# Encoder block: differential and windowed attention, gated merge, SwiGLU feed-forward

A Trainium2 kernel in Tile, and a series of changes to it. Each change is traced through the code, then its result is given.

The kernel normalises x and the meta tokens, transposes them into hi/lo pairs `hT_hi` and `hT_lo`, and projects 128-column slices of `w_in` with three matmul terms per product. Branch B (`attend_b`) runs windowed attention with sinks from SBUF tiles `kb`, `vb` and `qb`; branch A stores Q, K and V per head in DRAM and reloads them with `load_a`. In branch A, generators for scores, transposes, values and gate projections are interleaved by the string `SLOTS` under a manual order for the PE. Gates, branch outputs, the output projection and the feed-forward network follow, with the final norm stored tile by tile. Tile supplies the semaphores, and each tag's slots bound how far the engines run ahead.

## The inputs

The reference program's inputs, by name, type and shape:

~~~text
x: float32 [1, 1024, 1024]
meta_tokens: float32 [16, 1024]
norm_mix: float32 [1, 1024]
w_in: float32 [1, 1024, 4352]
lambda_q1: float32 [1, 64]
lambda_k1: float32 [1, 64]
lambda_q2: float32 [1, 64]
lambda_k2: float32 [1, 64]
subln_gain: float32 [1, 128]
sink_logits: float32 [1, 8]
w_branch_a: float32 [1, 512, 1024]
w_branch_b: float32 [1, 512, 1024]
w_out: float32 [1, 1024, 1024]
norm_ffn: float32 [1, 1024]
w_ff_gate: float32 [1, 1024, 2816]
w_ff_up: float32 [1, 1024, 2816]
w_ff_down: float32 [1, 2816, 1024]
norm_final: float32 [1024]
~~~

## The kernel

This version passes the check below.

~~~python
from contextlib import ExitStack
from itertools import chain
import concourse.bass as bass
import concourse.tile as tile
from concourse import mybir
from concourse.masks import make_identity
from concourse._compat import with_exitstack
F32 = mybir.dt.float32
F32R = mybir.dt.float32r
I32 = mybir.dt.int32
AF = mybir.ActivationFunctionType
ALU = mybir.AluOpType
AX = mybir.AxisListType
PSUM = bass.MemoryType.PSUM
DRAM = bass.MemoryType.DRAM
P = 128
S = 1024
D = 1024
NM = 16
L = S + NM
DC = D // P
NT = S // P
HD = 64
AH = 4
BH = 8
BG = 2
FF = 2816
NF = FF // P
EPS = 1e-6
LAMBDA_INIT = 0.2
FAR = 1e32
S_BUFS = (2, 2)
AT_BUFS = 2
QK_BUFS = 3
G_BUFS = 2
W_BUFS = 2
X_BUFS = 2
GT_BUFS = 4
WB_BUFS = 3
RAW_BUFS = 2
SC = 5
PP2 = 2
SLOTS = "sgsgsngsgsgstntnt"
T_LAG = 1
N_WAIT = 3
HOLD = 36
G_HEAD = 6
G_FIRST = 18
V_AT = 2
LAG = 2
E_STEPS = 1
GROUP = 2
O_POOL = (0, 2, 4)
SCHED = dict(schedule_with_timeline_sim=True)
C_QA, C_KA, C_VA, C_QB, C_KB, C_VB, C_GA, C_GB = 0, 512, 1024, 1536, 2048, 2176, 2304, 3328
@with_exitstack
def encoder_block(ctx: ExitStack, tc: tile.TileContext, x, meta, norm_mix, w_in, lq1, lk1, lq2, lk2,
                  subln, sink, w_ba, w_bb, w_o, norm_ffn, w_g, w_u, w_d, norm_final, out):
    nc = tc.nc
    x = x[0]
    out = out[0]
    w_in, w_ba, w_bb, w_o = w_in[0], w_ba[0], w_bb[0], w_o[0]
    w_g, w_u, w_d = w_g[0], w_u[0], w_d[0]
    def f32(ap):
        return ap.bitcast(F32)
    def pool(name, side="left", space=None, bufs=1):
        kw = {} if space is None else {"space": space}
        if space is not DRAM:
            kw["reuse_waits"] = "tile"
        cm = tc.tile_pool(name=name, bufs=bufs, side=side, **kw)
        p = cm.__enter__()
        return p, lambda: cm.__exit__(None, None, None)
    const, close_const = pool("const")
    small, close_small = pool("small", bufs=4)
    dram, close_dram = pool("dram", space=DRAM)
    def bank(p, tag, name, bufs):
        return p.tile([P, 512], F32, tag=tag, name=name, bufs=bufs)
    qa_d = [dram.tile([2, P, S], F32, name=f"qa_d{h}") for h in range(AH)]
    ka_d = [dram.tile([2, P, L], F32, name=f"ka_d{h}") for h in range(AH)]
    va_d = [dram.tile([P, 2, 9, P], F32, name=f"va_d{h}") for h in range(AH)]
    g_d = [dram.tile([P, S], F32, name=f"g_d{i}") for i in range(16)]
    ya_d = [dram.tile([P, S], F32, name=f"ya_d{h}") for h in range(4)]
    yb_d = [dram.tile([P, S], F32, name=f"yb_d{h}") for h in range(4)]
    ident = const.tile([P, P], F32, name="ident")
    make_identity(nc, ident)
    ones = const.tile([P, 1], F32, name="ones")
    nc.gpsimd.memset(ones, 1.0)
    neg_half = const.tile([P, 4], F32, name="neg_half")
    nc.gpsimd.memset(neg_half, -0.5)
    def split(hi, lo, src, lo_eng):
        nc.scalar.activation(hi, src, AF.Copy)
        lo_eng.tensor_tensor(lo, src, f32(hi), ALU.subtract)
    def rstd_of(ss, n, parts, name):
        r = small.tile([P, 1], F32, tag="rstd", name=name)
        nc.gpsimd.tensor_scalar(r[:parts], ss, 1.0 / n, EPS, ALU.mult, ALU.add)
        nc.gpsimd.tensor_tensor(r[:parts], r[:parts], neg_half[:parts, 0:1], ALU.pow)
        return r
    def row(p, src, n, name):
        t = p.tile([P, n], F32, name=name, bufs=1)
        nc.sync.dma_start(t, src.broadcast_to([P, n]))
        return t
    def normed(p, src, parts, gain, name, tag="xn", bufs=2):
        xn = p.tile([P, D], F32, tag=tag, name=f"xn_{name}", bufs=bufs)
        ss = small.tile([P, 1], F32, tag="ss", name=f"ss_{name}")
        nc.scalar.activation(xn[:parts], src, AF.Square, accum_out=ss[:parts])
        r = rstd_of(ss[:parts], D, parts, f"rstd_{name}")
        nc.vector.scalar_tensor_tensor(xn[:parts], src, r[:parts], gain[:parts], ALU.mult, ALU.mult)
        return xn
    def transposed(pp, xn, parts, hi, lo, at, name):
        for b in range(2):
            pt = pp(f"ptn_{name}_{b}").rearrange("p (c t) -> p c t", c=4)
            for c in range(4):
                k = 4 * b + c
                nc.tensor.transpose(pt[:, c, :parts], xn[:parts, k * P:(k + 1) * P], ident[:parts, :parts])
            h = hi[:, 4 * b:4 * b + 4, at:at + parts]
            nc.scalar.activation(h, pt[:, :, :parts], AF.Copy)
            nc.vector.tensor_tensor(lo[:, 4 * b:4 * b + 4, at:at + parts], pt[:, :, :parts], f32(h), ALU.subtract)
    acon, close_acon = pool("acon", "right")
    hpool, close_hpool = pool("hpool", "right")
    wpool, close_wpool = pool("wpool", "right")
    stage, close_stage = pool("stage", "right")
    psum2 = None
    psum1, close_psum1 = pool("psum1", space=PSUM)
    def pp_bank(name):
        return bank(psum1, "pp", name, 3 if psum1 is not psum2 else PP2)
    hT_hi = hpool.tile([P, DC, L], F32R, name="hT_hi")
    hT_lo = hpool.tile([P, DC, L], F32R, name="hT_lo")
    Q_CHUNKS = [(0, 512), (512, 512)]
    A_CHUNKS = [(0, 352), (352, 352), (704, 336)]
    KB_CHUNKS = [(0, 256), (256, 256), (512, 256), (768, 272)]
    QB_CHUNKS = [(0, 256), (256, 256), (512, 256), (768, 256)]
    K_CHUNKS = [(0, 384), (384, 384), (768, 272)]
    queue = []
    def prep(col, name, p=None):
        w = wpool.tile([P, DC, P], F32, tag="w", name=f"w_{name}", bufs=2)
        nc.sync.dma_start(w, w_in[:, col:col + P].rearrange("(c p) n -> p c n", p=P))
        p, bufs = (p, 1) if p else (wpool, W_BUFS)
        wh = p.tile([P, DC, P], F32R, tag="wh", name=f"wh_{name}", bufs=bufs)
        wl = p.tile([P, DC, P], F32R, tag="wl", name=f"wl_{name}", bufs=bufs)
        split(wh, wl, w, nc.gpsimd)
        return wh, wl
    order = [C_KB, C_QB, C_VB]
    for h in range(AH):
        order += [C_QA + h * P, C_VA + h * P, C_KA + h * P]
        if h == 1:
            order += [C_QB + 2 * P, C_QB + 3 * P]
    order += [C_GB + i * P for i in range(8)] + [C_GA + i * P for i in range(8)]
    prepped = {}
    def ensure(n):
        while order and len(prepped) < n:
            col = order.pop(0)
            prepped[col] = prep(col, f"c{col}")
    turning_v = []
    def project_steps(col, chunks, name, evac):
        wh, wl = prepped.pop(col)
        terms = [(wh, hT_hi), (wh, hT_lo), (wl, hT_hi)]
        for at, n in chunks:
            ps = pp_bank(f"pp_{name}_{at}")
            for c in range(DC):
                for i, (a, b) in enumerate(terms):
                    nc.tensor.matmul(ps[:, :n], a[:, c, :], b[:, c, at:at + n],
                                     start=(c == 0 and i == 0), stop=(c == DC - 1 and i == 2))
                if c == DC - 1:
                    evac(ps[:, :n], at, n)
                yield
    def project(col, chunks, name, evac):
        ensure(1)
        for i, _ in enumerate(project_steps(col, chunks, name, evac)):
            if i % DC == V_AT and turning_v:
                next(turning_v[0], None)
        ensure(W_BUFS - 1)
    def evac_split(scale, consume):
        def run(ps, at, n):
            st = stage.tile([P, 2, 512], F32R, tag="qk", name="qk_stage", bufs=QK_BUFS)
            hi, lo = st[:, 0, :n], st[:, 1, :n]
            if scale is None:
                nc.scalar.activation(hi, ps, AF.Copy)
                nc.vector.tensor_tensor(lo, ps, f32(hi), ALU.subtract)
            else:
                nc.scalar.activation(hi, ps, AF.Copy, scale=scale)
                nc.vector.scalar_tensor_tensor(lo, ps, scale, f32(hi), ALU.mult, ALU.subtract)
            consume(f32(st), at, n)
        return run
    def project_v(col, name, evac):
        vt = bpool.tile([P, L + NM], F32, tag="vt", name=f"vt_{name}", bufs=1)
        project(col, K_CHUNKS, name, lambda ps, at, n: nc.scalar.copy(vt[:, at:at + n], ps))
        nc.vector.tensor_copy(vt[:, L:L + NM], vt[:, S:L])
        def turn():
            for b in range(3):
                nb = 4 if b < 2 else 1
                kp = P if b < 2 else 2 * NM
                pt = pp_bank(f"pv_{name}_{b}").rearrange("p (c t) -> p c t", c=4)
                for i in range(nb):
                    k = 4 * b + i
                    nc.tensor.transpose(pt[:kp, i, :], vt[:, k * P:k * P + kp], ident)
                evac(pt[:kp, :nb, :], 4 * b, nb, kp)
                yield
        turning_v[:] = [turn()]
    def flush_v():
        for g in turning_v:
            for _ in g:
                pass
    bpool, close_bpool = pool("bpool")
    kb = [bpool.tile([P, 2, NT, 144], F32R, name=f"kb{g}") for g in range(BG)]
    vb = [bpool.tile([P, 9, P], F32R, name=f"vb{g}") for g in range(BG)]
    def kb_consume(st, at, n):
        b0, nb = at // P, n // P
        for g in range(BG):
            rows = slice(64 * g, 64 * g + 64)
            for hl in range(2):
                for var, dst in ((0, slice(64 * hl, 64 * hl + 64)), (1, slice(64 - 64 * hl, 128 - 64 * hl))):
                    nc.sync.dma_start(f32(kb[g])[dst, var, b0:b0 + nb, 0:P],
                                      st[rows, hl, :nb * P].rearrange("p (b k) -> p b k", k=P))
                    if n % P:
                        nc.sync.dma_start(f32(kb[g])[dst, var, :, P:144],
                                          st[rows, hl, nb * P:n].unsqueeze(1).broadcast_to([64, NT, NM]))
    def vb_evac(pt, k0, nb, kp):
        for g in range(BG):
            src = pt[:, :, 64 * g:64 * g + 64]
            hi = vb[g][:kp, k0:k0 + nb, 0:64]
            lo = vb[g][:kp, k0:k0 + nb, 64:128]
            nc.scalar.activation(hi, src, AF.Copy)
            nc.vector.tensor_tensor(lo, src, f32(hi), ALU.subtract)
    def new_qb(g):
        return bpool.tile([P, 4, S], F32R, tag="qb", name=f"qb{g}", bufs=1)
    def qb_steps(g, qb, jj):
        j = 2 * g + jj
        def consume(st, at, n):
            for par in range(2):
                for hl in range(2):
                    nc.sync.dma_start(f32(qb)[64 * hl:64 * hl + 64, 2 * jj + par, at:at + n],
                                      st[64 * par:64 * par + 64, hl, :n])
        return project_steps(C_QB + j * P, QB_CHUNKS if j < 2 else Q_CHUNKS, f"qb{j}", evac_split(qbs[:, j:j + 1], consume))
    def project_qb(g, qb):
        for jj in range(2):
            ensure(1)
            for _ in qb_steps(g, qb, jj):
                pass
            ensure(W_BUFS - 1)
    def attend_b(g, t, qb):
        nm = f"{g}_{t}"
        b0, b1 = max(t - 1, 0), min(t + 2, NT)
        nb = b1 - b0
        W = nb * 144
        j0 = b0 - t + 1
        tb = tbx[:, j0:j0 + nb, :].rearrange("p j k -> p (j k)")
        st = bpool.tile([P, 4, 432], F32, tag="bs", name=f"bs_{nm}", bufs=2)
        mn = small.tile([P, 4], F32, tag="bmn", name=f"bmn_{nm}")
        dn = small.tile([P, 4], F32, tag="bdn", name=f"bdn_{nm}")
        es = small.tile([P, 4], F32, tag="bes", name=f"bes_{nm}")
        hs = slice(4 * g, 4 * g + 4)
        for r in range(4):
            ps = bank(psum1, "bs", f"bps_{nm}_{r}", 2)
            for v in range(2):
                nc.tensor.matmul(ps[:, :W], qb[:, r, t * P:(t + 1) * P],
                                 kb[g][:, v, b0:b1, :].rearrange("p b k -> p (b k)"), start=(v == 0), stop=(v == 1))
            nc.vector.tensor_tensor_reduce(st[:, r, :W], ps[:, :W], tb, 2.0 ** -(4 * g + r + 1), nsink[:, 4 * g + r:4 * g + r + 1],
                                           ALU.add, ALU.min, mn[:, r:r + 1])
        nc.vector.tensor_tensor(es, mn, sinkb[:, hs], ALU.add)
        for r in range(4):
            nc.scalar.activation(st[:, r, :W], st[:, r, :W], AF.Exp, bias=mn[:, r:r + 1], scale=-1.0,
                                 accum_out=dn[:, r:r + 1])
        nc.scalar.activation(es, es, AF.Exp)
        nc.vector.tensor_tensor(dn, dn, es, ALU.add)
        nc.vector.reciprocal(dn, dn)
        for r in range(4):
            nc.gpsimd.tensor_scalar(st[:, r, :W], st[:, r, :W], dn[:, r:r + 1], 1.0, ALU.mult, ALU.mult)
        md = bpool.tile([P, 4, 2 * NM], F32, tag="bmd", name=f"bmd_{nm}", bufs=2)
        own = (t - b0) * 144 + P
        nc.gpsimd.tensor_copy(md.rearrange("p r (a k) -> p r a k", a=2),
                              st[:, :, own:own + NM].unsqueeze(2).broadcast_to([P, 4, 2, NM]))
        def finish():
            py = bank(psum1, "by", f"bpy_{nm}", 1)
            blocks = [(k, P, (k - b0) * 144) for k in range(b0, b1)] + [(8, 2 * NM, (t - b0) * 144 + P)]
            for k, kp, o in blocks:
                pt = bank(psum1, "bt", f"bpt_{nm}_{k}", 2).rearrange("p (r t) -> p r t", r=4)
                for r in range(4):
                    nc.tensor.transpose(pt[:kp, r, :], st[:, r, o:o + P] if k < 8 else md[:, r], ident)
                tr = bpool.tile([P, 2, 4, P], F32R, tag="btr", name=f"btr_{nm}_{k}", bufs=4)
                nc.scalar.activation(tr[:kp, 0], pt[:kp], AF.Copy)
                lo = tr[:, 1] if k < 8 else tr[:NM, 0]
                nc.vector.tensor_tensor(lo, pt[:lo.shape[0]], f32(tr[:lo.shape[0], 0]), ALU.subtract)
                for hl in range(2 if k < 8 else 1):
                    nc.tensor.matmul(py, vb[g][:kp, k, :], tr[:kp, hl].rearrange("p r t -> p (r t)"),
                                     start=(k == b0 and hl == 0), stop=(k == 8))
            y1 = bpool.tile([64, 512], F32, tag="by1", name=f"by1_{nm}", bufs=2)
            nc.scalar.copy(y1, py[64:128])
            nc.vector.tensor_tensor(y1, py[0:64], y1, ALU.add)
            for jj in range(2):
                for par in range(2):
                    r = 2 * jj + par
                    nc.sync.dma_start(yb_d[2 * g + jj][64 * par:64 * par + 64, t * P:(t + 1) * P],
                                      y1[:, r * P:(r + 1) * P])
        return finish
    qb = new_qb(0)
    qbs = acon.tile([P, 4], F32, name="qbs")
    for j in range(4):
        nc.gpsimd.memset(qbs[0:64, j:j + 1], -(2.0 ** (2 * j - 2)))
        nc.gpsimd.memset(qbs[64:128, j:j + 1], -(2.0 ** (2 * j - 1)))
    gmix = bpool.tile([P, D], F32, tag="bys", name="gmix", bufs=1)
    xts, xns, done, early = {}, {}, [], []
    def load_x(t):
        xts[t] = bpool.tile([P, D], F32, tag="btr", name=f"x_{t}", bufs=4)
        if t < NT:
            nc.sync.dma_start(xts[t], x[t * P:(t + 1) * P, :])
        else:
            nc.sync.dma_start(xts[t][:NM], meta)
    def norm_x(t):
        parts = P if t < NT else NM
        i = len(done)
        done.append(t)
        tag, bufs = ("vt", 1) if i % 3 == 2 else ("bs", 2)
        xns[t] = normed(bpool, xts.pop(t)[:parts], parts, gmix, f"a{t}", tag=tag, bufs=bufs)
    def turn_x(t):
        parts = P if t < NT else NM
        transposed(lambda name: bank(psum1, "bt", name, 2), xns.pop(t), parts, hT_hi, hT_lo, t * P, f"a{t}")
    def advance(n):
        while n > 0 and early:
            g, left = early[0]
            next(g)
            n -= 1
            if left == 1:
                early.pop(0)
            else:
                early[0] = (g, left - 1)
    load_x(0)
    nc.sync.dma_start(gmix, norm_mix.broadcast_to([P, D]))
    load_x(1)
    ensure(1)
    norm_x(0)
    load_x(2)
    norm_x(1)
    turn_x(0)
    ensure(2)
    load_x(3)
    norm_x(2)
    turn_x(1)
    p_kb = project_steps(C_KB, KB_CHUNKS, "kb", evac_split(None, kb_consume))
    p_q0 = qb_steps(0, qb, 0)
    p_q1 = qb_steps(0, qb, 1)
    prepped[C_QB + P] = prep(C_QB + P, "qbx", bpool)
    early += [(p_kb, DC), (p_q0, DC), (p_q1, DC)]
    advance(E_STEPS)
    load_x(NT)
    norm_x(3)
    turn_x(2)
    advance(E_STEPS)
    load_x(4)
    norm_x(4)
    turn_x(3)
    early += [(p_kb, DC), (p_q0, DC), (p_q1, DC)]
    advance(E_STEPS)
    load_x(5)
    norm_x(NT)
    norm_x(5)
    turn_x(4)
    advance(E_STEPS)
    load_x(6)
    norm_x(6)
    turn_x(NT)
    turn_x(5)
    early += [(p_kb, DC), (p_q0, DC), (p_q1, DC)]
    advance(E_STEPS)
    load_x(7)
    norm_x(7)
    turn_x(6)
    advance(E_STEPS)
    turn_x(7)
    early += [(p_kb, DC), (p_q0, DC), (p_q1, DC)]
    advance(100)
    dist = acon.tile([P, 1920], F32, name="dist")
    tbx = acon.tile([P, 3, 144], F32, name="tbx")
    for i in range(2):
        cols = slice(960 * i, 960 * i + 960)
        it = bpool.tile([P, 960], I32, tag="btr", name=f"it{i}", bufs=4)
        nc.gpsimd.iota(it, [[-1, 960]], base=896 - 960 * i, channel_multiplier=1)
        nc.vector.tensor_copy(dist[:, cols], it)
        neg = bpool.tile([P, 960], F32, tag="btr", name=f"neg{i}", bufs=4)
        nc.vector.tensor_scalar(neg, dist[:, cols], -1.0, None, ALU.mult)
        nc.vector.tensor_tensor(dist[:, cols], dist[:, cols], neg, ALU.max)
    far = bpool.tile([P, 384], F32, tag="btr", name="far", bufs=4)
    win = dist[:, 768:1152]
    nc.vector.tensor_scalar(far, win, 128.5, FAR, ALU.is_gt, ALU.mult)
    nc.vector.tensor_tensor(tbx[:, :, 0:P], win.rearrange("p (j k) -> p j k", j=3),
                            far.rearrange("p (j k) -> p j k", j=3), ALU.max)
    for j in range(3):
        nc.gpsimd.memset(tbx[:, j, P:144], 0.0 if j == 1 else FAR)
    no_dist = acon.tile([P, NM], F32, name="no_dist")
    nc.gpsimd.memset(no_dist, 0.0)
    far_a = acon.tile([P, 1], F32, name="far_a")
    nc.gpsimd.memset(far_a, 3e38)
    gsub = acon.tile([P, 1], F32, name="gsub")
    nc.sync.dma_start(gsub, subln.rearrange("o p -> p o"), allow_slow_non_contiguous=True)
    nc.vector.tensor_scalar(gsub, gsub, 1.0 - LAMBDA_INIT, None, ALU.mult)
    sinkb = acon.tile([P, BH], F32, name="sinkb")
    nc.sync.dma_start(sinkb, sink.broadcast_to([P, BH]))
    nsink = acon.tile([P, BH], F32, name="nsink")
    nc.vector.tensor_scalar(nsink, sinkb, -1.0, None, ALU.mult)
    neglam = acon.tile([P, 1], F32, name="neglam")
    lam_in = bpool.tile([P, 4, HD], F32, tag="by1", name="lam_in", bufs=2)
    for i, v in enumerate((lq1, lk1, lq2, lk2)):
        nc.sync.dma_start(lam_in[:, i, :], v.broadcast_to([P, HD]))
    lam_p = bpool.tile([P, 2, HD], F32, tag="bys", name="lam_p", bufs=1)
    nc.vector.tensor_tensor(lam_p, lam_in[:, 0::2, :], lam_in[:, 1::2, :], ALU.mult)
    lam_s = acon.tile([P, 2], F32, name="lam_s")
    nc.vector.tensor_reduce(lam_s, lam_p, AX.X, ALU.add)
    nc.scalar.activation(lam_s, lam_s, AF.Exp)
    nc.vector.tensor_scalar(neglam, lam_s[:, 1:2], lam_s[:, 0:1], LAMBDA_INIT, ALU.subtract, ALU.subtract)
    project_v(C_VB, "vb", vb_evac)
    flush_v()
    def project_a(h):
        def q_consume(st, at, n):
            for m in range(2):
                nc.sync.dma_start(qa_d[h][m, :, at:at + n].rearrange("(a d) t -> d a t", a=2),
                                  st[64 * m:64 * m + 64, :, :n])
        def k_consume(st, at, n):
            for m in range(2):
                nc.sync.dma_start(ka_d[h][m, :, at:at + n].rearrange("(a d) t -> d a t", a=2),
                                  st[64 * m:64 * m + 64, :, :n])
        def va_evac(pt, k0, nb, kp):
            vs = stage.tile([P, 2, 4, P], F32R, tag="qk", name="va_stage", bufs=QK_BUFS)
            hi, lo = vs[:kp, 0, :nb, :], vs[:kp, 1, :nb, :]
            nc.scalar.activation(hi, pt, AF.Copy)
            nc.vector.tensor_tensor(lo, pt, f32(hi), ALU.subtract)
            nc.sync.dma_start(va_d[h][:kp, :, k0:k0 + nb, :], f32(vs)[:kp, :, :nb, :])
        project(C_QA + h * P, Q_CHUNKS, f"qa{h}", evac_split(-(2.0 ** (2 * h - 1)), q_consume))
        project_v(C_VA + h * P, f"va{h}", va_evac)
        project(C_KA + h * P, K_CHUNKS, f"ka{h}", evac_split(None, k_consume))
    def units_b(g, qb):
        pending = None
        for t in range(NT):
            nxt = attend_b(g, t, qb)
            if pending:
                pending()
            pending = nxt
        pending()
    units_b(0, qb)
    project_a(0)
    project_a(1)
    qb = new_qb(1)
    project_qb(1, qb)
    units_b(1, qb)
    project_a(2)
    project_a(3)
    flush_v()
    close_bpool()
    close_psum1()
    def branch_w(p, o, src, nme):
        w = p.tile([P, 4, P], F32, tag="w", name=f"wbr{nme}_{o}", bufs=2)
        nc.sync.dma_start(w, src[:, o * P:(o + 1) * P].rearrange("(c p) n -> p c n", p=P))
        wh = p.tile([P, 2, 4, P], F32R, tag="wh", name=f"wbh{nme}_{o}", bufs=WB_BUFS)
        split(wh[:, 0], wh[:, 1], w, nc.gpsimd)
        return wh
    def branch_mm(ps, w, src, tk):
        for j in range(4):
            for n, (a, b) in enumerate(((0, 0), (0, 1), (1, 0))):
                nc.tensor.matmul(ps, w[:, a, j, :], src[j][:, b, tk],
                                 start=(j == 0 and n == 0), stop=(j == 3 and n == 2))
    def gate_steps():
        for i in range(16):
            def g_evac(ps, at, n, i=i):
                st = gstage.tile([P, 512], F32, tag="g", name="gate_stage", bufs=G_BUFS)
                nc.scalar.copy(st, ps)
                nc.sync.dma_start(g_d[i][:, at:at + n], st)
            ensure(1)
            col = (C_GB if i < 8 else C_GA) + (i % 8) * P
            for _ in project_steps(col, Q_CHUNKS, f"g{i}", g_evac):
                yield
            ensure(W_BUFS - 1)
    close_stage()
    gstage, close_stage = pool("gstage", "right")
    apool, close_apool = pool("apool")
    psum2, close_psum2 = pool("psum2", space=PSUM)
    psum1 = psum2
    def load_a(h):
        p = apool
        qs, ks = [None, None], [None, None]
        for m in (1, 0):
            q = qs[m] = p.tile([P, S], F32R, tag=f"q{m}", name=f"aq{h}_{m}")
            k = ks[m] = p.tile([P, 2, L], F32R, tag=f"k{m}", name=f"ak{h}_{m}")
            nc.sync.dma_start(f32(q), qa_d[h][m])
            nc.sync.dma_start(f32(k)[:, 0, :], ka_d[h][m])
            for hl in range(2):
                nc.sync.dma_start(f32(k)[64 - 64 * hl:128 - 64 * hl, 1, :], ka_d[h][m, 64 * hl:64 * hl + 64, :])
        v = p.tile([P, 2, 9, P], F32R, tag="v", name=f"av{h}")
        nc.sync.dma_start(f32(v)[:, :, 0:8, :], va_d[h][:, :, 0:8, :])
        nc.sync.dma_start(f32(v)[:2 * NM, 0, 8, :], va_d[h][:2 * NM, 0, 8, :])
        nc.sync.dma_start(f32(v)[2 * NM:3 * NM, 0, 8, :], va_d[h][:NM, 1, 8, :])
        return qs, ks, v
    def scores_a(h, t, ld, s):
        slope = 2.0 ** -(2 * (h + 1))
        qs, ks, _ = ld
        nm = f"{h}_{t}"
        mn = small.tile([P, 2, 4], F32, tag="amn", name=f"amn_{nm}")
        dn = small.tile([P, 2], F32, tag="adn", name=f"adn_{nm}")
        u0 = 896 - t * P
        for m in (1, 0):
            s[m] = apool.tile([P, L + 2 * NM], F32, tag=f"s{m}", name=f"as{m}_{nm}", bufs=S_BUFS[m])
            low = far_a
            for i, (k0, n) in enumerate(A_CHUNKS):
                ps = bank(psum2, "sc", f"aps_{nm}_{m}_{k0}", SC)
                for vv in range(2):
                    nc.tensor.matmul(ps[:, :n], qs[m][:, t * P:(t + 1) * P], ks[m][:, vv, k0:k0 + n],
                                     start=(vv == 0), stop=(vv == 1))
                parts = [(k0, min(k0 + n, S), dist[:, u0 + k0:u0 + min(k0 + n, S)])]
                if k0 + n > S:
                    parts.insert(0, (S, L, no_dist))
                for j, (a, b, far_by) in enumerate(parts):
                    nc.vector.tensor_tensor_reduce(s[m][:, a:b], ps[:, a - k0:b - k0], far_by, slope, low,
                                                   ALU.add, ALU.min, mn[:, m, i + j:i + j + 1])
                    low = mn[:, m, i + j:i + j + 1]
                if i < 2:
                    yield
            nc.scalar.activation(s[m][:, 0:L], s[m][:, 0:L], AF.Exp, bias=low, scale=-1.0, accum_out=dn[:, m:m + 1])
            nc.vector.reciprocal(dn[:, m:m + 1], dn[:, m:m + 1])
            if m:
                nc.gpsimd.tensor_scalar(
                    s[1][:, 0:L], s[1][:, 0:L], dn[:, 1:2], neglam, ALU.mult, ALU.mult)
            yield
        nc.vector.scalar_tensor_tensor(s[0][:, 0:L], s[0][:, 0:L], dn[:, 0:1], s[1][:, 0:L], ALU.mult, ALU.add)
        nc.gpsimd.tensor_copy(s[0][:, L:L + 2 * NM].rearrange("p (a k) -> p a k", a=2),
                              s[0][:, S:L].unsqueeze(1).broadcast_to([P, 2, NM]))
    def transpose_a(h, t, s, at_):
        i = t % 2
        for b in range(3):
            nb = 4 if b < 2 else 1
            kp = P if b < 2 else 3 * NM
            pt = bank(psum2, "sc", f"apt_{h}_{t}_{b}", SC).rearrange("p (k t) -> p k t", k=4)
            for j in range(nb):
                k = 4 * b + j
                nc.tensor.transpose(pt[:kp, j, :], s[:, k * P:k * P + kp], ident)
            hi = at_[:kp, 4 * b:4 * b + nb, 0, i * P:(i + 1) * P]
            lo = at_[:, 4 * b:4 * b + nb, 1, i * P:(i + 1) * P] if b < 2 else hi[:NM]
            nc.scalar.activation(hi, pt[:kp, :nb], AF.Copy)
            nc.vector.tensor_tensor(lo, pt[:lo.shape[0], :nb], f32(hi)[:lo.shape[0]], ALU.subtract)
            yield
    def values_a(h, t, v, at_, py):
        cols = slice(t % 4 // 2 * 256, t % 4 // 2 * 256 + 256)
        for part in range(3):
            for k in range(3 * part, 3 * part + 3):
                kp = P if k < 8 else 3 * NM
                for j, (a, b) in enumerate(((0, 0), (0, 1), (1, 0)) if k < 8 else ((0, 0),)):
                    nc.tensor.matmul(py[:, cols], v[:kp, a, k, :], at_[:kp, k, b, :],
                                     start=(k == 0 and j == 0), stop=(k == 8))
            yield
    def normed_a(h, c, py):
        nm = f"{h}_{c}"
        ysq = apool.tile([P, 512], F32, tag="ysq", name=f"ysq_{nm}", bufs=1)
        nc.scalar.activation(ysq, py, AF.Square)
        yg = apool.tile([P, 512], F32, tag="yg", name=f"yg_{nm}", bufs=2)
        nc.scalar.activation(yg, py, AF.Copy, scale=gsub)
        yield
        pst = bank(psum2, "sc", f"apst_{nm}", SC)
        for i in range(4):
            nc.tensor.matmul(pst[:, i:i + 1], ysq[:, i * P:(i + 1) * P], ones, start=True, stop=True)
        f = small.tile([P, 4], F32, tag="af", name=f"af_{nm}", bufs=2)
        nc.vector.tensor_scalar(f, pst[:, 0:4], 1.0 / P, EPS, ALU.mult, ALU.add)
        nc.gpsimd.tensor_tensor(f, f, neg_half, ALU.pow)
        for _ in range(N_WAIT):
            yield
        pf = bank(psum2, "sc", f"apf_{nm}", SC)
        for i in range(4):
            nc.tensor.transpose(pf[:, i * P:(i + 1) * P], f[:, i:i + 1].broadcast_to([P, P]), ident)
        nc.vector.tensor_tensor(yg, yg, pf, ALU.mult)
        nc.sync.dma_start(ya_d[h][:, c * 512:c * 512 + 512], yg)
        yield
    gates = gate_steps()
    n_gates = [256 - HOLD]
    def fill(n):
        while n > 0 and n_gates[0] > 0:
            n, n_gates[0] = n - 1, n_gates[0] - 1
            next(gates, None)
    acc = [None]
    def turn(done):
        h, t, s, at_, v = done
        yield from transpose_a(h, t, s[0], at_)
    def later(done):
        h, t, s, at_, v = done
        if t % 4 == 1:
            acc[0] = bank(psum2, "acc", f"apy_{h}_{t}", 1)
        yield from values_a(h, t, v, at_, acc[0])
        if t % 4 == 3:
            yield from normed_a(h, t // 4, acc[0])
    order_pe = tc.manual_schedule(engines={mybir.EngineType.PE})
    order_pe.__enter__()
    tiles, turning, tail = [], iter(()), []
    def step_tail():
        while tail and next(tail[0], True):
            tail.pop(0)
    for n in range(AH * NT + T_LAG):
        scoring, turning = iter(()), iter(())
        if n < AH * NT:
            h, t = divmod(n, NT)
            if t == 0:
                ld = load_a(h)
                fill(G_HEAD if h else G_FIRST)
            if t % 2 == 0:
                at_ = apool.tile([P, 9, 2, 256], F32R, tag="at", name=f"at{h}_{t}", bufs=AT_BUFS)
            s = [None, None]
            tiles.append((h, t, s, at_, ld[2]))
            scoring = scores_a(h, t, ld, s)
        if n >= T_LAG:
            turning = turn(tiles[n - T_LAG])
        for what in SLOTS:
            if what == "s":
                next(scoring, None)
            elif what == "t":
                next(turning, None)
            elif what == "n":
                step_tail()
            else:
                fill(1)
        for _ in scoring:
            pass
        for _ in turning:
            pass
        if n >= T_LAG and tiles[n - T_LAG][1] % 2:
            tail.append(later(tiles[n - T_LAG]))
    n_gates[0] += HOLD
    while tail:
        step_tail()
        fill(4)
    order_pe.__exit__(None, None, None)
    close_apool()
    fill(1000)
    ypool, close_ypool = pool("ypool")
    close_psum2()
    close_stage()
    close_wpool()
    close_hpool()
    close_acon()
    psum3, close_psum3 = pool("psum3", space=PSUM)
    def ps_bank(name):
        return bank(psum3, "bank", name, 8)
    ring, close_ring = pool("ring", "right")
    opool, close_opool = pool("opool", "right")
    def ring_tile(name):
        return ring.tile([P, 2, 2, DC, P], F32R, tag="w", name=name, bufs=2)
    wohs = [ring_tile(f"woh_{q}") for q in range(2)]
    tb = ypool.tile([P, DC, S], F32, name="tb")
    ybpool, close_yb = pool("ybpool")
    first_w = [branch_w(ypool, o, w_bb, "b") for o in range(2)]
    def load_y(p, src, nme):
        ys = []
        for j in range(4):
            raw = ypool.tile([P, S], F32, tag="raw", name=f"raw_{nme}{j}", bufs=RAW_BUFS)
            nc.sync.dma_start(raw, src[j])
            ys.append(p.tile([P, 2, S], F32R, name=f"{nme}{j}"))
            split(ys[j][:, 0], ys[j][:, 1], raw, nc.vector)
        return ys
    yb = load_y(ybpool, yb_d, "yb")
    def gated(i, o, half, w, src):
        tk = slice(half * 512, half * 512 + 512)
        gt = ypool.tile([P, 512], F32, tag="gt", name=f"gt_{i}_{o}_{half}", bufs=GT_BUFS)
        nc.sync.dma_start(gt, g_d[8 * i + o][:, tk])
        nc.scalar.activation(gt, gt, AF.Sigmoid)
        ps = ps_bank(f"ppa_{o}_{half}_{i}")
        branch_mm(ps, w, src, tk)
        return gt, ps, tk
    for o in range(DC):
        w = first_w[o] if o < 2 else branch_w(ypool, o, w_bb, "b")
        for half in range(2):
            gt, ps, tk = gated(0, o, half, w, yb)
            nc.vector.tensor_tensor(tb[:, o, tk], gt, ps, ALU.mult)
    close_yb()
    yapool, close_ya = pool("yapool")
    ya = load_y(yapool, ya_d, "ya")
    mpool, close_mpool = pool("mpool", "right")
    mT = mpool.tile([P, DC, 2, S], F32R, name="mT")
    for o in range(DC):
        w = branch_w(ypool, o, w_ba, "a")
        for half in range(2):
            gt, ps, tk = gated(1, o, half, w, ya)
            nc.vector.tensor_tensor(gt, gt, ps, ALU.mult)
            nc.gpsimd.tensor_tensor(gt, gt, tb[:, o, tk], ALU.add)
            split(mT[:, o, 0, tk], mT[:, o, 1, tk], gt, nc.vector)
    wos = []
    def prep_wo(q):
        cols = slice(q * 256, q * 256 + 256)
        wh = (wohs[q] if q < 2 else ring_tile(f"woh_{q}")).rearrange("p a b c n -> p a (b c n)").rearrange("p a (c n) -> p a c n", n=256)
        for c in range(0, DC, 4):
            w = ring.tile([P, 4, 256], F32, tag="xn", name=f"wo_{q}_{c}", bufs=X_BUFS)
            nc.sync.dma_start(w, w_o[c * P:(c + 4) * P, cols].rearrange("(c p) n -> p c n", p=P))
            split(wh[:, 0, c:c + 4], wh[:, 1, c:c + 4], w, nc.gpsimd)
        wos.append(wh)
    prep_wo(0)
    prep_wo(1)
    close_ya()
    close_ypool()
    h2pool, close_h2 = pool("h2pool")
    h2 = h2pool.tile([P, NT, D], F32, name="h2")
    for t in range(NT):
        nc.sync.dma_start(h2[:, t, :], x[t * P:(t + 1) * P, :])
    hnpool, close_hn = pool("hnpool")
    hn_hi = hnpool.tile([P, DC, S], F32R, name="hn_hi")
    hn_lo = hnpool.tile([P, DC, S], F32R, name="hn_lo")
    gffn = row(opool, norm_ffn, D, "gffn")
    def out_proj(t, q):
        ps = ps_bank(f"po_{q}_{t}")
        cols = slice(q * 256, q * 256 + 256)
        tk = slice(t * P, (t + 1) * P)
        for c in range(DC):
            for n, (a, b) in enumerate(((0, 0), (0, 1), (1, 0))):
                nc.tensor.matmul(ps[:, :256], mT[:, c, a, tk], wos[q][:, b, c, :],
                                 start=(c == 0 and n == 0), stop=(c == DC - 1 and n == 2))
        nc.vector.tensor_tensor(h2[:, t, cols], h2[:, t, cols], ps[:, :256], ALU.add)
    for t in range(NT):
        out_proj(t, 0)
    prep_wo(2)
    for t in range(NT):
        out_proj(t, 1)
    prep_wo(3)
    for t in range(NT):
        out_proj(t, 2)
    def prep_ff(f):
        wh = ring_tile(f"wff_{f}")
        for i, src in enumerate((w_g, w_u)):
            w = ring.tile([P, DC, P], F32, tag="xn", name=f"wf{i}_{f}", bufs=X_BUFS)
            nc.sync.dma_start(w, src[:, f * P:(f + 1) * P].rearrange("(c p) n -> p c n", p=P))
            split(wh[:, i, 0], wh[:, i, 1], w, nc.gpsimd)
        return wh
    ahead = prep_ff(0)
    xns = {}
    def turn_f(t):
        transposed(ps_bank, xns.pop(t), P, hn_hi, hn_lo, t * P, f"f{t}")
    order_pe = tc.manual_schedule(engines={mybir.EngineType.PE})
    order_pe.__enter__()
    for t in range(NT):
        out_proj(t, 3)
        if t >= LAG:
            turn_f(t - LAG)
        xns[t] = normed(ring, h2[:, t, :], P, gffn, f"f{t}", bufs=X_BUFS)
    close_mpool()
    close_opool()
    gpool, close_gpool = pool("gpool", "right")
    def prep_down(f):
        wd = gpool.tile([P, D], F32, tag="wd", name=f"wd_{f}", bufs=2)
        nc.sync.dma_start(wd, w_d[f * P:(f + 1) * P, :])
        wdh = gpool.tile([P, 2, D], F32R, tag="wdh", name=f"wdh_{f}", bufs=GROUP + 1)
        split(wdh[:, 0], wdh[:, 1], wd, nc.gpsimd)
        return wdh
    def gate_up(f, ws, act):
        for half in range(2):
            tk = slice(half * 512, half * 512 + 512)
            pgu = [ps_bank(f"pgu_{f}_{half}_{i}") for i in range(2)]
            for i in range(2):
                for c in range(DC):
                    for n, (a, b) in enumerate(((0, hn_hi), (0, hn_lo), (1, hn_hi))):
                        nc.tensor.matmul(pgu[i], ws[:, i, a, c, :], b[:, c, tk],
                                         start=(c == 0 and n == 0), stop=(c == DC - 1 and n == 2))
                if i == 0:
                    yield
            sg = gpool.tile([P, 512], F32, tag="sg", name=f"sg_{f}_{half}", bufs=2)
            nc.scalar.activation(sg, pgu[0], AF.Silu)
            nc.vector.tensor_tensor(sg, sg, pgu[1], ALU.mult)
            split(act[:, 0, tk], act[:, 1, tk], sg, nc.vector)
            yield
    def down(g0, acts, wds, t, after=None):
        tk = slice(t * P, (t + 1) * P)
        last = len(acts) - 1
        for half in range(2):
            cols = slice(half * 512, half * 512 + 512)
            ps = ps_bank(f"pd_{g0}_{t}_{half}")
            for i, (act, wdh) in enumerate(zip(acts, wds)):
                for n, (a, b) in enumerate(((0, 0), (0, 1), (1, 0))):
                    nc.tensor.matmul(ps, act[:, a, tk], wdh[:, b, cols],
                                     start=(i == 0 and n == 0), stop=(i == last and n == 2))
            nc.vector.tensor_tensor(h2[:, t, cols], h2[:, t, cols], ps, ALU.add)
            if after:
                after(half, cols)
    def finish(t):
        p, tag, bufs = (gpool, "wd", 2) if t % 2 else (ring, "xn", X_BUFS)
        o = p.tile([P, D], F32, tag=tag, name=f"o_{t}", bufs=bufs)
        ss = small.tile([P, 2], F32, tag="ss2", name=f"ss_o{t}")
        def square(half, cols):
            nc.scalar.activation(o[:, cols], h2[:, t, cols], AF.Square, accum_out=ss[:, half:half + 1])
        down(g0, acts, wds, t, square)
        r = small.tile([P, 1], F32, tag="rstd", name=f"rstd_o{t}")
        nc.vector.tensor_tensor(r, ss[:, 0:1], ss[:, 1:2], ALU.add)
        nc.vector.tensor_scalar(r, r, 1.0 / D, EPS, ALU.mult, ALU.add)
        nc.gpsimd.tensor_tensor(r, r, neg_half[:, 0:1], ALU.pow)
        if t < NT - 1:
            if t in O_POOL:
                nc.scalar.activation(o, h2[:, t, :], AF.Copy, scale=r)
                nc.gpsimd.tensor_tensor(o, o, nfin, ALU.mult)
            else:
                nc.vector.scalar_tensor_tensor(o, h2[:, t, :], r, nfin, ALU.mult, ALU.mult)
            nc.sync.dma_start(out[t * P:(t + 1) * P, :], o)
        else:
            for i in range(2):
                cols = slice(i * 512, i * 512 + 512)
                nc.vector.scalar_tensor_tensor(o[:, cols], h2[:, t, cols], r, nfin[:, cols], ALU.mult, ALU.mult)
                nc.sync.dma_start(out[t * P:(t + 1) * P, cols], o[:, cols])
    acts, wds, g0 = [], [], 0
    late = list(range(NT - LAG, NT))
    for f in range(NF):
        ws, ahead = ahead, None
        wds.append(prep_down(f))
        acts.append(gpool.tile([P, 2, S], F32R, tag="act", name=f"act_{f}", bufs=GROUP + 1))
        for _ in gate_up(f, ws, acts[-1]):
            if late:
                turn_f(late.pop(0))
        if f == 0:
            order_pe.__exit__(None, None, None)
        if f + 1 < NF:
            ahead = prep_ff(f + 1)
        if len(acts) < GROUP and f + 1 < NF:
            continue
        if f + 1 == NF:
            nfin = row(gpool, norm_final.rearrange("(o n) -> o n", o=1), D, "nfin")
        for t in range(NT):
            if f + 1 < NF:
                down(g0, acts, wds, t)
            else:
                finish(t)
        acts, wds, g0 = [], [], f + 1
    for close in (close_gpool, close_ring, close_hn, close_h2, close_psum3, close_dram, close_small, close_const):
        close()
_INS = ['x', 'meta_tokens', 'norm_mix', 'w_in', 'lambda_q1', 'lambda_k1', 'lambda_q2', 'lambda_k2',
        'subln_gain', 'sink_logits', 'w_branch_a', 'w_branch_b', 'w_out', 'norm_ffn', 'w_ff_gate',
        'w_ff_up', 'w_ff_down', 'norm_final']
_OUTS = [((1, 1024, 1024), 'float32')]
def kernel(**inputs):
    import numpy as _np
    import concourse.bacc as _bacc
    import concourse.tile as _tile
    from concourse import mybir as _mybir
    from concourse.bass_utils import run_bass_kernel_spmd as _run
    nc = _bacc.Bacc("TRN2", target_bir_lowering=False, num_devices=1)
    arrays, args = {}, []
    for name in _INS:
        a = _np.ascontiguousarray(inputs[name])
        arrays[f"in_{name}_dram"] = a
        args.append(nc.dram_tensor(f"in_{name}_dram", a.shape, _mybir.dt.from_np(a.dtype), kind="ExternalInput").ap())
    for i, (shape, dtype) in enumerate(_OUTS):
        dt = _mybir.dt.from_np(_np.dtype(dtype))
        args.append(nc.dram_tensor(f"out_{i}_dram", shape, dt, kind="ExternalOutput").ap())
    with _tile.TileContext(nc, **SCHED) as tc:
        encoder_block(tc, *args)
    r = _run(nc, [arrays], core_ids=[0])
    got = tuple(r.results[0][f"out_{i}_dram"] for i in range(len(_OUTS)))
    return got[0]
~~~

## The check

Each version is built for the chip and then run in the instruction-level simulator with its race detector on. The run must end, and the outputs must be finite and agree with the reference within bounds. A version can fail by a data race (a PSUM bank conflict among them), a semaphore race, a deadlock, NaN or inf, wrong values, a read of memory that it has not written, or a refusal by the build. The simulator fills memory that was never written with NaN and refuses most reads of bytes that still belong to an earlier tile. Tile gives a tile its slot at its first write; tiles of one tag take their slots in the order in which the code first writes them, while other ready work may be reordered; a deadlock over slots is found when the kernel is built.

## Change 1, to the kernel above

This one passes the check and is taken as given; a later change starts from it.

~~~diff
--- before.py
+++ after.py
@@ -99,7 +99,7 @@
         t = p.tile([P, n], F32, name=name, bufs=1)
         nc.sync.dma_start(t, src.broadcast_to([P, n]))
         return t
-    def normed(p, src, parts, gain, name, tag="xn", bufs=2):
+    def normed(p, src, parts, gain, name, tag="xn", bufs=2, on_pool=False):
         xn = p.tile([P, D], F32, tag=tag, name=f"xn_{name}", bufs=bufs)
         ss = small.tile([P, 1], F32, tag="ss", name=f"ss_{name}")
         nc.scalar.activation(xn[:parts], src, AF.Square, accum_out=ss[:parts])
~~~

## Change 2, on top of change 1

This one passes the check and is taken as given; later changes start from it.

~~~diff
--- before.py
+++ after.py
@@ -104,7 +104,11 @@
         ss = small.tile([P, 1], F32, tag="ss", name=f"ss_{name}")
         nc.scalar.activation(xn[:parts], src, AF.Square, accum_out=ss[:parts])
         r = rstd_of(ss[:parts], D, parts, f"rstd_{name}")
-        nc.vector.scalar_tensor_tensor(xn[:parts], src, r[:parts], gain[:parts], ALU.mult, ALU.mult)
+        if on_pool:
+            nc.gpsimd.tensor_scalar(xn[:parts], src, r[:parts], 1.0, ALU.mult, ALU.mult)
+            nc.gpsimd.tensor_tensor(xn[:parts], xn[:parts], gain[:parts], ALU.mult)
+        else:
+            nc.vector.scalar_tensor_tensor(xn[:parts], src, r[:parts], gain[:parts], ALU.mult, ALU.mult)
         return xn
     def transposed(pp, xn, parts, hi, lo, at, name):
         for b in range(2):
~~~

## Change 3, on top of change 2

~~~diff
--- before.py
+++ after.py
@@ -29,33 +29,32 @@
 EPS = 1e-6
 LAMBDA_INIT = 0.2
 FAR = 1e32
-S_BUFS = (2, 2)
+SC = 5
+N_WAIT = 3
+PP2 = 2
+COMBINE_POOL = (0, 1, 2, 3)
+SLOTS = "tgsgsngstgsgsntnt"
+S_BUFS = (3, 2)
 AT_BUFS = 2
-QK_BUFS = 3
 G_BUFS = 2
-W_BUFS = 2
-X_BUFS = 2
+HOLD = 36
 GT_BUFS = 4
 WB_BUFS = 3
 RAW_BUFS = 2
-SC = 5
-PP2 = 2
-SLOTS = "sgsgsngsgsgstntnt"
+G_HEAD = 4
+G_FIRST = 18
+QK_BUFS = 3
+W_BUFS = 2
+X_BUFS = 2
 T_LAG = 1
-N_WAIT = 3
-HOLD = 36
-G_HEAD = 6
-G_FIRST = 18
-V_AT = 2
 LAG = 2
-E_STEPS = 1
+E_STEPS = 2
 GROUP = 2
-O_POOL = (0, 2, 4)
 SCHED = dict(schedule_with_timeline_sim=True)
 C_QA, C_KA, C_VA, C_QB, C_KB, C_VB, C_GA, C_GB = 0, 512, 1024, 1536, 2048, 2176, 2304, 3328
 @with_exitstack
 def encoder_block(ctx: ExitStack, tc: tile.TileContext, x, meta, norm_mix, w_in, lq1, lk1, lq2, lk2,
-                  subln, sink, w_ba, w_bb, w_o, norm_ffn, w_g, w_u, w_d, norm_final, out):
+                  subln, sink, w_ba, w_bb, w_o, norm_ffn, w_g, w_u, w_d, norm_final, out, dbg=None):
     nc = tc.nc
     x = x[0]
     out = out[0]
@@ -145,7 +144,7 @@
         return wh, wl
     order = [C_KB, C_QB, C_VB]
     for h in range(AH):
-        order += [C_QA + h * P, C_VA + h * P, C_KA + h * P]
+        order += [C_QA + h * P, C_KA + h * P, C_VA + h * P]
         if h == 1:
             order += [C_QB + 2 * P, C_QB + 3 * P]
     order += [C_GB + i * P for i in range(8)] + [C_GA + i * P for i in range(8)]
@@ -154,7 +153,6 @@
         while order and len(prepped) < n:
             col = order.pop(0)
             prepped[col] = prep(col, f"c{col}")
-    turning_v = []
     def project_steps(col, chunks, name, evac):
         wh, wl = prepped.pop(col)
         terms = [(wh, hT_hi), (wh, hT_lo), (wl, hT_hi)]
@@ -169,9 +167,8 @@
                 yield
     def project(col, chunks, name, evac):
         ensure(1)
-        for i, _ in enumerate(project_steps(col, chunks, name, evac)):
-            if i % DC == V_AT and turning_v:
-                next(turning_v[0], None)
+        for _ in project_steps(col, chunks, name, evac):
+            pass
         ensure(W_BUFS - 1)
     def evac_split(scale, consume):
         def run(ps, at, n):
@@ -189,21 +186,14 @@
         vt = bpool.tile([P, L + NM], F32, tag="vt", name=f"vt_{name}", bufs=1)
         project(col, K_CHUNKS, name, lambda ps, at, n: nc.scalar.copy(vt[:, at:at + n], ps))
         nc.vector.tensor_copy(vt[:, L:L + NM], vt[:, S:L])
-        def turn():
-            for b in range(3):
-                nb = 4 if b < 2 else 1
-                kp = P if b < 2 else 2 * NM
-                pt = pp_bank(f"pv_{name}_{b}").rearrange("p (c t) -> p c t", c=4)
-                for i in range(nb):
-                    k = 4 * b + i
-                    nc.tensor.transpose(pt[:kp, i, :], vt[:, k * P:k * P + kp], ident)
-                evac(pt[:kp, :nb, :], 4 * b, nb, kp)
-                yield
-        turning_v[:] = [turn()]
-    def flush_v():
-        for g in turning_v:
-            for _ in g:
-                pass
+        for b in range(3):
+            nb = 4 if b < 2 else 1
+            kp = P if b < 2 else 2 * NM
+            pt = pp_bank(f"pv_{name}_{b}").rearrange("p (c t) -> p c t", c=4)
+            for i in range(nb):
+                k = 4 * b + i
+                nc.tensor.transpose(pt[:kp, i, :], vt[:, k * P:k * P + kp], ident)
+            evac(pt[:kp, :nb, :], 4 * b, nb, kp)
     bpool, close_bpool = pool("bpool")
     kb = [bpool.tile([P, 2, NT, 144], F32R, name=f"kb{g}") for g in range(BG)]
     vb = [bpool.tile([P, 9, P], F32R, name=f"vb{g}") for g in range(BG)]
@@ -411,7 +401,6 @@
     nc.scalar.activation(lam_s, lam_s, AF.Exp)
     nc.vector.tensor_scalar(neglam, lam_s[:, 1:2], lam_s[:, 0:1], LAMBDA_INIT, ALU.subtract, ALU.subtract)
     project_v(C_VB, "vb", vb_evac)
-    flush_v()
     def project_a(h):
         def q_consume(st, at, n):
             for m in range(2):
@@ -428,8 +417,8 @@
             nc.vector.tensor_tensor(lo, pt, f32(hi), ALU.subtract)
             nc.sync.dma_start(va_d[h][:kp, :, k0:k0 + nb, :], f32(vs)[:kp, :, :nb, :])
         project(C_QA + h * P, Q_CHUNKS, f"qa{h}", evac_split(-(2.0 ** (2 * h - 1)), q_consume))
+        project(C_KA + h * P, K_CHUNKS, f"ka{h}", evac_split(None, k_consume))
         project_v(C_VA + h * P, f"va{h}", va_evac)
-        project(C_KA + h * P, K_CHUNKS, f"ka{h}", evac_split(None, k_consume))
     def units_b(g, qb):
         pending = None
         for t in range(NT):
@@ -446,7 +435,6 @@
     units_b(1, qb)
     project_a(2)
     project_a(3)
-    flush_v()
     close_bpool()
     close_psum1()
     def branch_w(p, o, src, nme):
@@ -518,7 +506,7 @@
             nc.scalar.activation(s[m][:, 0:L], s[m][:, 0:L], AF.Exp, bias=low, scale=-1.0, accum_out=dn[:, m:m + 1])
             nc.vector.reciprocal(dn[:, m:m + 1], dn[:, m:m + 1])
             if m:
-                nc.gpsimd.tensor_scalar(
+                (nc.gpsimd if t % 4 in COMBINE_POOL else nc.vector).tensor_scalar(
                     s[1][:, 0:L], s[1][:, 0:L], dn[:, 1:2], neglam, ALU.mult, ALU.mult)
             yield
         nc.vector.scalar_tensor_tensor(s[0][:, 0:L], s[0][:, 0:L], dn[:, 0:1], s[1][:, 0:L], ALU.mult, ALU.add)
@@ -614,10 +602,7 @@
                 step_tail()
             else:
                 fill(1)
-        for _ in scoring:
-            pass
-        for _ in turning:
-            pass
+        next(scoring, None)
         if n >= T_LAG and tiles[n - T_LAG][1] % 2:
             tail.append(later(tiles[n - T_LAG]))
     n_gates[0] += HOLD
@@ -784,7 +769,7 @@
         nc.vector.tensor_scalar(r, r, 1.0 / D, EPS, ALU.mult, ALU.add)
         nc.gpsimd.tensor_tensor(r, r, neg_half[:, 0:1], ALU.pow)
         if t < NT - 1:
-            if t in O_POOL:
+            if t in (0, 2, 4):
                 nc.scalar.activation(o, h2[:, t, :], AF.Copy, scale=r)
                 nc.gpsimd.tensor_tensor(o, o, nfin, ALU.mult)
             else:
~~~

The change reworks the tuning constants, projects K before V, turns V inside `project_v`, and replaces the loops that drain `scoring` and `turning` by one `next(scoring, None)`. Two things are to be checked: whether the steps of `SLOTS` plus that call carry `scores_a` through its closing writes to `s[0]`, and whether `order` lists columns in the sequence in which `project_a` pops them from `prepped`.

`scores_a` yields three times for each `m` in `(1, 0)`: twice through `if i < 2:` and once after the `reciprocal`. That makes six yields. The closing `scalar_tensor_tensor` and the `tensor_copy` into `s[0][:, L:L + 2 * NM]` stand behind the sixth and need a seventh call. `SLOTS = "tgsgsngstgsgsntnt"` holds five `s`, and `next(scoring, None)` makes six. The next pass rebinds `scoring`, so neither instruction is ever emitted.

`order` lists `C_QA`, `C_KA`, `C_VA` for each head, the sequence in which `project_a` projects, and the two `C_QB` columns follow head 1, where `project_qb(1, qb)` stands. Every `prepped.pop(col)` finds its column.

In its third block `transpose_a` reads columns 1024:1072 of `s[0]` (k = 8, kp = 48). Columns 1040:1072 have no writer left in `apool`. Bytes that no earlier pool wrote are NaN, and the transpose moves them into `pt`. Columns 0:1040 stay uncombined exponentials, a second fault, but they are finite, so the NaN is met first.

Verdict: it produces NaN or inf.

Result: the version produced NaN or inf.

~~~text
NonfiniteError: apt_0_1_2_3711 has 2048 nan elements, 33.33333333333333%
~~~

## Change 4, on top of change 2

~~~diff
--- before.py
+++ after.py
@@ -29,33 +29,33 @@
 EPS = 1e-6
 LAMBDA_INIT = 0.2
 FAR = 1e32
+SC = 5
+N_WAIT = 3
+PP2 = 2
+COMBINE_POOL = (0, 1, 2, 3)
+SLOTS = "sgsgsngsgsgstntnt"
 S_BUFS = (2, 2)
 AT_BUFS = 2
-QK_BUFS = 3
 G_BUFS = 2
-W_BUFS = 2
-X_BUFS = 2
+HOLD = 36
 GT_BUFS = 4
 WB_BUFS = 3
 RAW_BUFS = 2
-SC = 5
-PP2 = 2
-SLOTS = "sgsgsngsgsgstntnt"
-T_LAG = 1
-N_WAIT = 3
-HOLD = 36
 G_HEAD = 6
 G_FIRST = 18
+QK_BUFS = 3
+W_BUFS = 2
+X_BUFS = 2
+T_LAG = 1
 V_AT = 2
 LAG = 2
 E_STEPS = 1
 GROUP = 2
-O_POOL = (0, 2, 4)
 SCHED = dict(schedule_with_timeline_sim=True)
 C_QA, C_KA, C_VA, C_QB, C_KB, C_VB, C_GA, C_GB = 0, 512, 1024, 1536, 2048, 2176, 2304, 3328
 @with_exitstack
 def encoder_block(ctx: ExitStack, tc: tile.TileContext, x, meta, norm_mix, w_in, lq1, lk1, lq2, lk2,
-                  subln, sink, w_ba, w_bb, w_o, norm_ffn, w_g, w_u, w_d, norm_final, out):
+                  subln, sink, w_ba, w_bb, w_o, norm_ffn, w_g, w_u, w_d, norm_final, out, dbg=None):
     nc = tc.nc
     x = x[0]
     out = out[0]
@@ -411,7 +411,6 @@
     nc.scalar.activation(lam_s, lam_s, AF.Exp)
     nc.vector.tensor_scalar(neglam, lam_s[:, 1:2], lam_s[:, 0:1], LAMBDA_INIT, ALU.subtract, ALU.subtract)
     project_v(C_VB, "vb", vb_evac)
-    flush_v()
     def project_a(h):
         def q_consume(st, at, n):
             for m in range(2):
@@ -518,7 +517,7 @@
             nc.scalar.activation(s[m][:, 0:L], s[m][:, 0:L], AF.Exp, bias=low, scale=-1.0, accum_out=dn[:, m:m + 1])
             nc.vector.reciprocal(dn[:, m:m + 1], dn[:, m:m + 1])
             if m:
-                nc.gpsimd.tensor_scalar(
+                (nc.gpsimd if t % 4 in COMBINE_POOL else nc.vector).tensor_scalar(
                     s[1][:, 0:L], s[1][:, 0:L], dn[:, 1:2], neglam, ALU.mult, ALU.mult)
             yield
         nc.vector.scalar_tensor_tensor(s[0][:, 0:L], s[0][:, 0:L], dn[:, 0:1], s[1][:, 0:L], ALU.mult, ALU.add)
@@ -784,7 +783,7 @@
         nc.vector.tensor_scalar(r, r, 1.0 / D, EPS, ALU.mult, ALU.add)
         nc.gpsimd.tensor_tensor(r, r, neg_half[:, 0:1], ALU.pow)
         if t < NT - 1:
-            if t in O_POOL:
+            if t in (0, 2, 4):
                 nc.scalar.activation(o, h2[:, t, :], AF.Copy, scale=r)
                 nc.gpsimd.tensor_tensor(o, o, nfin, ALU.mult)
             else:
~~~

The change regroups the constants, adds an unused `dbg` argument, selects the combine engine through `COMBINE_POOL`, and removes the `flush_v()` after `project_v(C_VB, "vb", vb_evac)`. Two things are to be checked: whether `vb_evac` has written `vb` before the matmuls of `units_b(0, qb)` read it, and whether every step of that `turn` reads `vt` before the next `project_v` writes its single slot.

`project_v(C_VB, "vb", vb_evac)` ends with `turning_v[:] = [turn()]`, a generator that has not started: no transpose of `vt` and no `vb_evac` has been emitted. What still advances it is `next(turning_v[0], None)` inside `project`. `units_b(0, qb)` comes next and calls no `project`. After `attend_b` for t = 1 it runs `finish` of t = 0, whose matmul reads `vb[g][:kp, k, :]` with g = 0, k = 0. The only writer of `vb[0]` is `vb_evac`, traced later, so the matmul has no earlier write to wait for.

The three turn steps come at i = 2 and i = 10 of the 16 steps of head 0's Q projection, and at i = 2 of its V projection. That V projection's first `nc.scalar.copy` into the new `vt` is emitted with c = 7, before i = 7. All three reads of the old `vt` therefore precede its reuse.

The first place breaks: `units_b(0, qb)` multiplies by `vb[0]` while it has never been written. On a chip the same matmul would take arbitrary bytes into `py`.

Verdict: it reads memory that it has not written, or goes out of bounds.

Result: the version read memory that it had not written, or went out of bounds.

~~~text
RuntimeError: Attempt to read data for sbuf tensor vb0_130 (id: 13) accessed memory that's uninitialized
~~~

## Change 5, on top of change 2

~~~diff
--- before.py
+++ after.py
@@ -29,33 +29,32 @@
 EPS = 1e-6
 LAMBDA_INIT = 0.2
 FAR = 1e32
+SC = 5
+N_WAIT = 2
+PP2 = 2
+COMBINE_POOL = (0, 1, 2, 3)
+SLOTS = "sgssngssgstgntgnt"
 S_BUFS = (2, 2)
 AT_BUFS = 2
-QK_BUFS = 3
 G_BUFS = 2
-W_BUFS = 2
-X_BUFS = 2
+HOLD = 36
 GT_BUFS = 4
 WB_BUFS = 3
 RAW_BUFS = 2
-SC = 5
-PP2 = 2
-SLOTS = "sgsgsngsgsgstntnt"
+G_HEAD = 4
+G_FIRST = 18
+QK_BUFS = 3
+W_BUFS = 2
+X_BUFS = 2
 T_LAG = 1
-N_WAIT = 3
-HOLD = 36
-G_HEAD = 6
-G_FIRST = 18
-V_AT = 2
 LAG = 2
-E_STEPS = 1
+E_STEPS = 2
 GROUP = 2
-O_POOL = (0, 2, 4)
 SCHED = dict(schedule_with_timeline_sim=True)
 C_QA, C_KA, C_VA, C_QB, C_KB, C_VB, C_GA, C_GB = 0, 512, 1024, 1536, 2048, 2176, 2304, 3328
 @with_exitstack
 def encoder_block(ctx: ExitStack, tc: tile.TileContext, x, meta, norm_mix, w_in, lq1, lk1, lq2, lk2,
-                  subln, sink, w_ba, w_bb, w_o, norm_ffn, w_g, w_u, w_d, norm_final, out):
+                  subln, sink, w_ba, w_bb, w_o, norm_ffn, w_g, w_u, w_d, norm_final, out, dbg=None):
     nc = tc.nc
     x = x[0]
     out = out[0]
@@ -145,7 +144,7 @@
         return wh, wl
     order = [C_KB, C_QB, C_VB]
     for h in range(AH):
-        order += [C_QA + h * P, C_VA + h * P, C_KA + h * P]
+        order += [C_QA + h * P, C_KA + h * P, C_VA + h * P]
         if h == 1:
             order += [C_QB + 2 * P, C_QB + 3 * P]
     order += [C_GB + i * P for i in range(8)] + [C_GA + i * P for i in range(8)]
@@ -154,7 +153,6 @@
         while order and len(prepped) < n:
             col = order.pop(0)
             prepped[col] = prep(col, f"c{col}")
-    turning_v = []
     def project_steps(col, chunks, name, evac):
         wh, wl = prepped.pop(col)
         terms = [(wh, hT_hi), (wh, hT_lo), (wl, hT_hi)]
@@ -169,9 +167,8 @@
                 yield
     def project(col, chunks, name, evac):
         ensure(1)
-        for i, _ in enumerate(project_steps(col, chunks, name, evac)):
-            if i % DC == V_AT and turning_v:
-                next(turning_v[0], None)
+        for _ in project_steps(col, chunks, name, evac):
+            pass
         ensure(W_BUFS - 1)
     def evac_split(scale, consume):
         def run(ps, at, n):
@@ -189,21 +186,14 @@
         vt = bpool.tile([P, L + NM], F32, tag="vt", name=f"vt_{name}", bufs=1)
         project(col, K_CHUNKS, name, lambda ps, at, n: nc.scalar.copy(vt[:, at:at + n], ps))
         nc.vector.tensor_copy(vt[:, L:L + NM], vt[:, S:L])
-        def turn():
-            for b in range(3):
-                nb = 4 if b < 2 else 1
-                kp = P if b < 2 else 2 * NM
-                pt = pp_bank(f"pv_{name}_{b}").rearrange("p (c t) -> p c t", c=4)
-                for i in range(nb):
-                    k = 4 * b + i
-                    nc.tensor.transpose(pt[:kp, i, :], vt[:, k * P:k * P + kp], ident)
-                evac(pt[:kp, :nb, :], 4 * b, nb, kp)
-                yield
-        turning_v[:] = [turn()]
-    def flush_v():
-        for g in turning_v:
-            for _ in g:
-                pass
+        for b in range(3):
+            nb = 4 if b < 2 else 1
+            kp = P if b < 2 else 2 * NM
+            pt = pp_bank(f"pv_{name}_{b}").rearrange("p (c t) -> p c t", c=4)
+            for i in range(nb):
+                k = 4 * b + i
+                nc.tensor.transpose(pt[:kp, i, :], vt[:, k * P:k * P + kp], ident)
+            evac(pt[:kp, :nb, :], 4 * b, nb, kp)
     bpool, close_bpool = pool("bpool")
     kb = [bpool.tile([P, 2, NT, 144], F32R, name=f"kb{g}") for g in range(BG)]
     vb = [bpool.tile([P, 9, P], F32R, name=f"vb{g}") for g in range(BG)]
@@ -411,7 +401,6 @@
     nc.scalar.activation(lam_s, lam_s, AF.Exp)
     nc.vector.tensor_scalar(neglam, lam_s[:, 1:2], lam_s[:, 0:1], LAMBDA_INIT, ALU.subtract, ALU.subtract)
     project_v(C_VB, "vb", vb_evac)
-    flush_v()
     def project_a(h):
         def q_consume(st, at, n):
             for m in range(2):
@@ -428,8 +417,8 @@
             nc.vector.tensor_tensor(lo, pt, f32(hi), ALU.subtract)
             nc.sync.dma_start(va_d[h][:kp, :, k0:k0 + nb, :], f32(vs)[:kp, :, :nb, :])
         project(C_QA + h * P, Q_CHUNKS, f"qa{h}", evac_split(-(2.0 ** (2 * h - 1)), q_consume))
+        project(C_KA + h * P, K_CHUNKS, f"ka{h}", evac_split(None, k_consume))
         project_v(C_VA + h * P, f"va{h}", va_evac)
-        project(C_KA + h * P, K_CHUNKS, f"ka{h}", evac_split(None, k_consume))
     def units_b(g, qb):
         pending = None
         for t in range(NT):
@@ -446,7 +435,6 @@
     units_b(1, qb)
     project_a(2)
     project_a(3)
-    flush_v()
     close_bpool()
     close_psum1()
     def branch_w(p, o, src, nme):
@@ -518,7 +506,7 @@
             nc.scalar.activation(s[m][:, 0:L], s[m][:, 0:L], AF.Exp, bias=low, scale=-1.0, accum_out=dn[:, m:m + 1])
             nc.vector.reciprocal(dn[:, m:m + 1], dn[:, m:m + 1])
             if m:
-                nc.gpsimd.tensor_scalar(
+                (nc.gpsimd if t % 4 in COMBINE_POOL else nc.vector).tensor_scalar(
                     s[1][:, 0:L], s[1][:, 0:L], dn[:, 1:2], neglam, ALU.mult, ALU.mult)
             yield
         nc.vector.scalar_tensor_tensor(s[0][:, 0:L], s[0][:, 0:L], dn[:, 0:1], s[1][:, 0:L], ALU.mult, ALU.add)
@@ -614,10 +602,7 @@
                 step_tail()
             else:
                 fill(1)
-        for _ in scoring:
-            pass
-        for _ in turning:
-            pass
+        next(scoring, None)
         if n >= T_LAG and tiles[n - T_LAG][1] % 2:
             tail.append(later(tiles[n - T_LAG]))
     n_gates[0] += HOLD
@@ -784,7 +769,7 @@
         nc.vector.tensor_scalar(r, r, 1.0 / D, EPS, ALU.mult, ALU.add)
         nc.gpsimd.tensor_tensor(r, r, neg_half[:, 0:1], ALU.pow)
         if t < NT - 1:
-            if t in O_POOL:
+            if t in (0, 2, 4):
                 nc.scalar.activation(o, h2[:, t, :], AF.Copy, scale=r)
                 nc.gpsimd.tensor_tensor(o, o, nfin, ALU.mult)
             else:
~~~

The change sets new `SLOTS`, `N_WAIT`, `G_HEAD` and `E_STEPS`, turns V inside `project_v` after K, and replaces the draining loops by one `next(scoring, None)`. Two things are to be checked: whether the steps of `SLOTS` plus that call finish `scores_a` and `transpose_a` for every tile, and whether each projection step run by `advance(E_STEPS)` reads only columns of `hT_hi` and `hT_lo` already written.

`SLOTS = "sgssngssgstgntgnt"` holds six `s` and three `t`. `scores_a` yields six times, three per `m`, and its closing `scalar_tensor_tensor` and `tensor_copy` stand behind the sixth yield; `next(scoring, None)` is the seventh call and emits both. `transpose_a` emits each of its three blocks before the matching yield, so three `t` steps complete it. With `T_LAG = 1` a tile's transposes come one pass after its closing writes, and 33 passes cover 32 tiles.

`advance(E_STEPS)` is called six times before `advance(100)`, 12 steps in all. The first group is queued after `turn_x(1)` and holds 8 steps each of `p_kb`, `p_q0` and `p_q1` on chunk `(0, 256)`. Twelve steps use the 8 of `p_kb` and 4 of `p_q0`, all on columns 0:256, which `turn_x(0)` and `turn_x(1)` wrote. The other 84 of 96 steps run after `turn_x(7)`.

`project_v` now turns V before it returns, so `vb` is written before `units_b(0, qb)`, and `order` matches the Q, K, V pops.

Verdict: it passes the check.

Result: the version passed the check.

## Change 6, on top of change 2

~~~diff
--- before.py
+++ after.py
@@ -29,33 +29,34 @@
 EPS = 1e-6
 LAMBDA_INIT = 0.2
 FAR = 1e32
-S_BUFS = (2, 2)
+SC = 5
+N_WAIT = 3
+PP2 = 2
+COMBINE_POOL = (0, 1, 2, 3)
+SLOTS = "tgsgsngstgsgsntnt"
+S_BUFS = (3, 2)
 AT_BUFS = 2
-QK_BUFS = 3
 G_BUFS = 2
-W_BUFS = 2
-X_BUFS = 2
+HOLD = 36
 GT_BUFS = 4
 WB_BUFS = 3
 RAW_BUFS = 2
-SC = 5
-PP2 = 2
-SLOTS = "sgsgsngsgsgstntnt"
-T_LAG = 1
-N_WAIT = 3
-HOLD = 36
 G_HEAD = 6
 G_FIRST = 18
+QK_BUFS = 3
+W_BUFS = 2
+X_BUFS = 2
+T_LAG = 2
 V_AT = 2
+O_POOL = (0, 2, 4)
 LAG = 2
 E_STEPS = 1
 GROUP = 2
-O_POOL = (0, 2, 4)
 SCHED = dict(schedule_with_timeline_sim=True)
 C_QA, C_KA, C_VA, C_QB, C_KB, C_VB, C_GA, C_GB = 0, 512, 1024, 1536, 2048, 2176, 2304, 3328
 @with_exitstack
 def encoder_block(ctx: ExitStack, tc: tile.TileContext, x, meta, norm_mix, w_in, lq1, lk1, lq2, lk2,
-                  subln, sink, w_ba, w_bb, w_o, norm_ffn, w_g, w_u, w_d, norm_final, out):
+                  subln, sink, w_ba, w_bb, w_o, norm_ffn, w_g, w_u, w_d, norm_final, out, dbg=None):
     nc = tc.nc
     x = x[0]
     out = out[0]
@@ -518,7 +519,7 @@
             nc.scalar.activation(s[m][:, 0:L], s[m][:, 0:L], AF.Exp, bias=low, scale=-1.0, accum_out=dn[:, m:m + 1])
             nc.vector.reciprocal(dn[:, m:m + 1], dn[:, m:m + 1])
             if m:
-                nc.gpsimd.tensor_scalar(
+                (nc.gpsimd if t % 4 in COMBINE_POOL else nc.vector).tensor_scalar(
                     s[1][:, 0:L], s[1][:, 0:L], dn[:, 1:2], neglam, ALU.mult, ALU.mult)
             yield
         nc.vector.scalar_tensor_tensor(s[0][:, 0:L], s[0][:, 0:L], dn[:, 0:1], s[1][:, 0:L], ALU.mult, ALU.add)
~~~

The change raises `T_LAG` to 2 and `S_BUFS` to `(3, 2)`, changes `SLOTS`, and selects the combine engine through `COMBINE_POOL`. Two things are to be checked: whether the PE order lets each slot of tags `s0`, `at` and `v` be released before a later instruction in that order depends on its reuse, and whether `apool` with the third `s0` slot fits in SBUF beside the open pools.

Pass n scores tile n and transposes tile n - 2. The three `s0` slots make tile n reuse the slot of tile n - 3, whose transposes were all emitted in pass n - 1. Tiles 2p and 2p + 1 share an `at` tile, filled in passes 2p + 2 and 2p + 3. With three `n` per pass, the matmuls of `values_a` on it end by pass 2p + 5, even behind the five steps of `normed_a`; the slot's next pair is first written in pass 2p + 6. Head h reads `v` last in pass 8h + 10, and the next head's `v` is first read in pass 8h + 12. The loops over `scoring` and `turning` emit whatever `SLOTS` leaves.

Per partition `apool` takes 98,496 bytes, of which `s0` is 3 × 4,288. `hpool` takes 66,560, `wpool` 24,576, `gstage` 4,096, and `acon`, `small` and `const` about 11,400. The sum is near 205,100. The Trainium skill's page "SBUF — State Buffer" gives about 208 KiB, 212,992 bytes, so the third slot fits.

Verdict: it passes the check.

Result: the version passed the check.
